# Rotating the next head pair's projection through PSUM banks 3, 7 and 1 in the stick-breaking attention, with a new fill schedule and new waits

A Trainium2 kernel in raw Bass, reviewed for correctness before it was run.

## The reference

~~~python
import jax, jax.numpy as jnp
from jax import lax
import numpy as np
D_MODEL = 1024
BATCH = 1
SEQ = 1024
DEPTH = 2
CHUNK = 64
Q_BLOCK = 2 * CHUNK
N_MIXERS = 2
CONV_WIDTH = 3
MIX_WIDTH = D_MODEL
SB_HEADS = 16
SB_HEAD_DIM = MIX_WIDTH // SB_HEADS
N_MEM = 256
MEM_HEADS = 4
MEM_HEAD_DIM = 128
MEM_WIDTH = MEM_HEADS * MEM_HEAD_DIM
IN_WIDTH = 3 * MIX_WIDTH + MEM_WIDTH
OUT_WIDTH = MIX_WIDTH + MEM_WIDTH
D_FF = -(-(8 * D_MODEL) // (3 * 256)) * 256
N_CONV_LAYERS = (DEPTH + N_MIXERS - 1) // N_MIXERS
EPS = 1e-6
kernel_name = "hybrid_shortconv_stickbreaking_memxattn"
def rmsnorm(x, g):
    xf = x.astype(jnp.float32)
    y = xf * lax.rsqrt(jnp.mean(xf * xf, axis=-1, keepdims=True) + EPS)
    return (y * g.astype(jnp.float32)).astype(x.dtype)
def short_conv_mixer(b_gate, c_gate, u, w_conv):
    y = c_gate * u
    y = lax.conv_general_dilated(
        y, w_conv[:, None, :].astype(y.dtype),
        window_strides=(1,),
        padding=[(CONV_WIDTH - 1, 0)],
        dimension_numbers=("NWC", "WIO", "NWC"),
        feature_group_count=y.shape[-1])
    return b_gate * y
def stick_breaking_attention(q, k, v):
    b, h, s, dh = q.shape
    n_blk = s // Q_BLOCK
    scale = dh ** -0.5
    kf = k.astype(jnp.float32)
    vf = v.astype(jnp.float32)
    q_blocks = q.astype(jnp.float32).reshape(b, h, n_blk, Q_BLOCK, dh).transpose(2, 0, 1, 3, 4)
    key_pos = jnp.arange(s)
    def block(args):
        qb, t0 = args
        t = t0 + jnp.arange(Q_BLOCK)
        mask = key_pos[None, :] < t[:, None]
        z = jnp.einsum("bhqd,bhkd->bhqk", qb, kf) * scale
        log_keep = jnp.where(mask, jax.nn.log_sigmoid(-z), 0.0)
        later = lax.cumsum(log_keep, axis=3, reverse=True) - log_keep
        log_a = jax.nn.log_sigmoid(z) + later
        a = jnp.where(mask, jnp.exp(log_a), 0.0)
        return jnp.einsum("bhqk,bhkd->bhqd", a, vf)
    out = lax.map(block, (q_blocks, jnp.arange(n_blk) * Q_BLOCK))
    return out.transpose(1, 2, 0, 3, 4).reshape(b, h, s, dh).astype(q.dtype)
def memory_cross_attention(q, mem_kv, g_q, g_k):
    b, s, _ = q.shape
    m = mem_kv.shape[1]
    k, v = jnp.split(mem_kv, 2, axis=-1)
    qh = rmsnorm(q.reshape(b, s, MEM_HEADS, MEM_HEAD_DIM), g_q)
    kh = rmsnorm(k.reshape(b, m, MEM_HEADS, MEM_HEAD_DIM), g_k)
    vh = v.reshape(b, m, MEM_HEADS, MEM_HEAD_DIM)
    scores = jnp.einsum("bshd,bmhd->bhsm", qh, kh).astype(jnp.float32) * (MEM_HEAD_DIM ** -0.5)
    p = jax.nn.softmax(scores, axis=-1).astype(vh.dtype)
    o = jnp.einsum("bhsm,bmhd->bshd", p, vh)
    return o.reshape(b, s, MEM_WIDTH)
def setup_inputs(seed: int = 0) -> dict:
    key = jax.random.key(seed)
    ks = jax.random.split(key, 13)
    f32 = jnp.float32
    x = jax.random.normal(ks[0], (BATCH, SEQ, D_MODEL), f32)
    mem = jax.random.normal(ks[1], (BATCH, N_MEM, D_MODEL), f32)
    w_in = jax.random.normal(ks[2], (DEPTH, D_MODEL, IN_WIDTH), f32) * D_MODEL ** -0.5
    w_out = jax.random.normal(ks[3], (DEPTH, OUT_WIDTH, D_MODEL), f32) * OUT_WIDTH ** -0.5
    w_mem_kv = jax.random.normal(ks[4], (DEPTH, D_MODEL, 2 * MEM_WIDTH), f32) * D_MODEL ** -0.5
    w_conv = jax.random.normal(ks[5], (N_CONV_LAYERS, CONV_WIDTH, MIX_WIDTH), f32) * CONV_WIDTH ** -0.5
    w_ffn_in = jax.random.normal(ks[6], (DEPTH, D_MODEL, 2 * D_FF), f32) * D_MODEL ** -0.5
    w_ffn_out = jax.random.normal(ks[7], (DEPTH, D_FF, D_MODEL), f32) * D_FF ** -0.5
    g_mix = 1.0 + 0.02 * jax.random.normal(ks[8], (DEPTH, D_MODEL), f32)
    g_mem = 1.0 + 0.02 * jax.random.normal(ks[9], (DEPTH, D_MODEL), f32)
    g_ffn = 1.0 + 0.02 * jax.random.normal(ks[10], (DEPTH, D_MODEL), f32)
    g_q = 1.0 + 0.02 * jax.random.normal(ks[11], (DEPTH, MEM_HEAD_DIM), f32)
    g_k = 1.0 + 0.02 * jax.random.normal(ks[12], (DEPTH, MEM_HEAD_DIM), f32)
    return {"x": x, "mem": mem, "w_in": w_in, "w_out": w_out, "w_mem_kv": w_mem_kv,
            "w_conv": w_conv, "w_ffn_in": w_ffn_in, "w_ffn_out": w_ffn_out,
            "g_mix": g_mix, "g_mem": g_mem, "g_ffn": g_ffn, "g_q": g_q, "g_k": g_k}
def reference(x, mem, w_in, w_out, w_mem_kv, w_conv, w_ffn_in, w_ffn_out,
              g_mix, g_mem, g_ffn, g_q, g_k):
    b, s, _ = x.shape
    for i in range(DEPTH):
        h = rmsnorm(x, g_mix[i])
        proj = h @ w_in[i]
        p0, p1, p2 = jnp.split(proj[..., :3 * MIX_WIDTH], 3, axis=-1)
        q_mem = proj[..., 3 * MIX_WIDTH:]
        if i % N_MIXERS == 0:
            mixed = short_conv_mixer(p0, p1, p2, w_conv[i // N_MIXERS])
        else:
            def heads(t):
                return t.reshape(b, s, SB_HEADS, SB_HEAD_DIM).transpose(0, 2, 1, 3)
            o = stick_breaking_attention(heads(p0), heads(p1), heads(p2))
            mixed = o.transpose(0, 2, 1, 3).reshape(b, s, MIX_WIDTH)
        mem_kv = rmsnorm(mem, g_mem[i]) @ w_mem_kv[i]
        mem_out = memory_cross_attention(q_mem, mem_kv, g_q[i], g_k[i])
        x = x + jnp.concatenate([mixed, mem_out], axis=-1) @ w_out[i]
        h = rmsnorm(x, g_ffn[i])
        gate, up = jnp.split(h @ w_ffn_in[i], 2, axis=-1)
        x = x + (jax.nn.silu(gate) * up) @ w_ffn_out[i]
    return x
_drawn_inputs = setup_inputs
def setup_inputs(seed=0):
    import zlib
    import numpy as np
    out = dict(_drawn_inputs(seed))
    spreads = {}
    factors = {'g_mem': 8.0, 'g_ffn': 3.366, 'g_q': 8.0, 'g_k': 8.0}
    for name, (base, spread) in spreads.items():
        noise = np.random.default_rng([zlib.crc32(name.encode()), seed]).standard_normal(out[name].shape)
        drawn = base * np.exp(spread * noise) if base else spread * noise
        out[name] = __import__('jax').numpy.asarray(drawn.astype(out[name].dtype))
    for name, factor in factors.items():
        out[name] = (out[name] * factor).astype(out[name].dtype)
    return out
~~~

## The kernel before

This version passed the check below.

Parts that the change does not touch are left out, as marked.

~~~python
from contextlib import ExitStack
import numpy as np
import concourse.bass as bass
from concourse import mybir
F32 = mybir.dt.float32
F32R = mybir.dt.float32r
ALU = mybir.AluOpType
ACT = mybir.ActivationFunctionType
AX_X = mybir.AxisListType.X
P = 128
SEQ, DM, LAYERS = 1024, 1024, 2
KB = DM // P
HALF = 512
NMEM, MHEADS = 256, 4
SHEAD = 64
FF = 2816
FBLK = FF // P
PAIRS = FBLK - 3
TURNS = (PAIRS - 2) // 2
PRODUCTS = 7
CHUNK = FBLK // 2
DOWN_UNITS = 2 * KB
EPS = 1e-6
UCOLS = KB * P
WSLOTS = 3
MASKED = -1.0e30
A_UNITS = 2 * MHEADS
B_UNITS = MHEADS
C_UNITS = 3 * KB
E_UNITS = 3 * (KB // 2)
LEAD = 3
F_UNITS = 2 * LEAD
LAYER_UNITS = B_UNITS + C_UNITS + E_UNITS + F_UNITS
UNITS = LAYERS * (A_UNITS + LAYER_UNITS)
# ... lines 35 to 59 left out
def trunk(nc, xT, memT, wpack, vectors, out):
# ... lines 61 to 76 left out
    PAIR_SLABS, DOWN_SLABS = KB * UNITS, KB * UNITS + 2 * KB * PAIRS * LAYERS
    def slabs(first, n):
        return wpack[bass.ds(first, n)].rearrange("a d -> (a d)").rearrange("(q d) -> q d", q=P)
    with ExitStack() as ctx:
        arena_bytes = (nc.sbuf_usable_end - nc.sbuf_base) // 32 * 32 - 32
        arena = ctx.enter_context(nc.sbuf_tensor("arena", [P, arena_bytes // 4], F32))
# ... lines 83 to 91 left out
        def sem(name):
            return ctx.enter_context(nc.semaphore(name))
        x = place("x", [P, KB, SEQ], F32)
        xg_hi = place("xg_hi", [P, KB, SEQ], F32R)
        xg_lo = place("xg_lo", [P, KB, SEQ], F32R)
        raw, w_hi, w_lo, slot_at = [], [], [], []
        for s in range(WSLOTS):
            slot_at.append(cursor[0])
            raw.append(place(f"raw{s}", [P, UCOLS], F32))
            w_hi.append(place(f"w_hi{s}", [P, UCOLS], F32R))
            w_lo.append(place(f"w_lo{s}", [P, UCOLS], F32R))
        R = place("R", [P, SEQ], F32)
        ident = place("ident", [P, P], F32)
# ... lines 105 to 126 left out
        Z = cursor[0]
# ... lines 128 to 153 left out
        ME = Z + 48 * K1 + 32
# ... lines 155 to 176 left out
        XH, XL = 32 * K1, 64 * K1
        TILE_AT = [(Z, Z + 8 * K1), (Z + 16 * K1, Z + 24 * K1), (Z + 32 * K1, Z + 40 * K1)] + \
# ... lines 179 to 198 left out
        ACT_AT = [(Z + 8 * j * K1, Z + (8 * j + 4) * K1) for j in range(6)] + \
# ... lines 200 to 202 left out
        STAGE_AT = [Z + (48 + 4 * j) * K1 for j in range(5)] + [at + 4 * j * K1 for j in (5, 6, 7) for at in (XH, XL)]
        stage = [place(f"stage{j}", [P, SEQ], F32, STAGE_AT[j]) for j in range(CHUNK)]
        ps = ctx.enter_context(nc.psum_tensor("ps", [P, 8, HALF], F32))
        def banks(b, n=2):
            return ps[:, b:b + n, :].rearrange("p a c -> p (a c)")
        d_kv = nc.dram_tensor("d_kv", (LAYERS, 4, P, MHEADS * NMEM), F32R, kind="Internal").ap()
        d_me = nc.dram_tensor("d_me", (P, MHEADS, SEQ), F32, kind="Internal").ap()
        d_mix = nc.dram_tensor("d_mix", (KB - 1, P, SEQ), F32, kind="Internal").ap()
        d_act = nc.dram_tensor("d_act", (FBLK, P, SEQ), F32, kind="Internal").ap()
        d_x = nc.dram_tensor("d_x", (P, KB, SEQ), F32, kind="Internal").ap()
# ... lines 213 to 277 left out
        keep_ready = sem("keep_ready")
        sig_ready = sem("sig_ready")
        scanned = sem("scanned")
        a_ready = sem("a_ready")
# ... lines 282 to 331 left out
        GATED, STORED = LEAD + 2 * PAIRS, (LEAD - 1 + PAIRS, 1 + PAIRS)
        def granule_source(i, p, q):
            return tsum[:, q // 4, :] if q in (1, 4) else quads[i][p][:, (0, 0, 1, 3, 1, 2, 1)[q], :]
        STAGED = (5, 5, 4) + (1,) * (CHUNK - 3)
        def stage_of(i, c, j):
            s = j if c else j % 3
            return s, 16 * (STAGED[s] * (i + 1) if c else STAGED[s] * i + j // 3 + 1)
        def tile_source(q):
            k0, h = {0: (0, 0), 1: (0, 1), 3: (4, 0), 4: (0, 0), 5: (0, 1), 6: (4, 1)}[q]
            return x[:, k0:k0 + 4, ln[h]]
        def pair_loads(i, c):
            return 16 * (((PAIRS + 1) // 2, PAIRS // 2)[c % 2] * i + c // 2 + 1)
        def act_tile(j):
            return (0, 0, 1, 1, 2, 2, 3, 3, 4, 4, 5)[j]
        def split_order(nu):
            if nu == 2:
                return [(m, h) for m in (5, 6, 0, 1, 2, 3, 4, 7) for h in range(2)]
            if nu % 2 == 0:
                return [(m, h) for m in range(KB) for h in range(2)]
            return [(m, h) for h in range(2) for m in range(KB - 2)] + \
                   [(m, h) for h in range(2) for m in (KB - 2, KB - 1)]
        def split_count(nu, m, h):
            return 2 * KB * nu + split_order(nu).index((m, h)) + 1
        def head_place(hh, par):
            rows = slice(0, SHEAD), slice(SHEAD, P)
            return (1 + par if hh else 0), rows[hh], rows[1 - hh]
        def key_count(r, t):
            return 2 * P * t + (r + 1) * P
        def chunk_cols(t, c):
            return 3 * P if c == t else 4 * P
        CHUNKS_BEFORE = [sum(j % 4 + 1 for j in range(it)) for it in range(9)]
        ITEMS, ROWS, CHUNKS = 8, 16, CHUNKS_BEFORE[8]
        FILL = [(3, 3), (2, 2, 2), (4, 1, 1, 1), (0, 2, 1, 1, 1), (3, 3), (2, 2, 2), (4, 2, 1, 1), (0, 4, 0, 0, 0)]
        assert sum(map(sum, FILL)) == 6 * KB
        ENDS = {}
        steps = 0
        for it, counts in enumerate(FILL):
            for place_, n in enumerate(counts):
                for piece in range(6):
                    if steps < KB * (piece + 1) <= steps + n:
                        ENDS[it, place_] = piece
                steps += n
        assert len(ENDS) == 6
        ln = slice(0, HALF), slice(HALF, SEQ)
        mix_order = [(m, h) for h in range(2) for m in range(KB - 1)] + [(KB - 1, h) for h in range(2)]
        BATCHES = 4 * MHEADS
        @block.sync
        def _(sp):
            for name, src in vectors:
                dst = {"gain": gain, "taps": taps, "g_heads": g_heads}[name]
                sp.dma_start(dst[:], src).then_inc(consts_in, 16)
            for s in range(WSLOTS):
                sp.dma_start(raw[s][:], slabs(KB * s, KB)).then_inc(raw_landed[s], 16)
                if s == 0:
                    for h in range(2):
                        sp.dma_start(mem[:, 4 * h:4 * h + 4, :], memT[:, 4 * h:4 * h + 4, :]).then_inc(mem_in[h], 16)
            def load(u, more=0):
                s = u % WSLOTS
                sp.wait_ge(w_lo_ready, more + (u - WSLOTS + 1))
                sp.dma_start(raw[s][:], slabs(more * KB + KB * u, KB)).then_inc(raw_landed[s], 16)
            def ffn(i):
                u0, f0, v0 = base["F", i]
                nu = 2 * i + 1
# ... lines 395 to 471 left out
        def _(pool):
# ... lines 473 to 507 left out
            for i in range(LAYERS):
# ... lines 509 to 516 left out
                if i % 2 == 1:
# ... lines 518 to 523 left out
                    def weigh(row, par, r, t):
                        n = key_count(r, t)
                        pool.wait_ge(scanned, row + 1)
                        pool.wait_ge(sig_ready, row + 1)
                        pool.tensor_tensor(sig[:, par, r, 0:n - 1], sig[:, par, r, 0:n - 1],
                                           keep[:, par, r, 1:n], ALU.mult).then_inc(a_ready, 1)
                    def pair(hp, last):
                        for it in range(ITEMS):
                            if not (last and it == ITEMS - 1):
                                for r in range(1 if last else 2):
                                    weigh(hp * ROWS + (2 * (it + 1) + r), (it + 1) % 2, r, (it + 1) % 4)
                            if not last:
                                rows = slice(it // 4 * SHEAD, (it // 4 + 1) * SHEAD)
                                toks = slice(it % 4 * 2 * P, (it % 4 + 1) * 2 * P)
                                pool.wait_ge(o_sum_ready, hp * ITEMS + (it + 1))
                                pool.dma_start(d_mix[bass.ds(hp, 1), rows, toks].rearrange("a p c -> (a p) c"),
                                               o_sum[rows, it % 2, :]).then_inc(so_stored[it % 2], 16)
                            elif it == 1:
                                for p in range(2):
                                    pool.wait_ge(so_stored[p], 16 * ITEMS // 2 * (KB - 1))
# ... lines 544 to 580 left out
                for c in range(2):
                    for j in range(CHUNK):
                        if c == 0:
                            if j == 0:
                                pool.wait_ge(g_lo_ready, p0 + PRODUCTS * PAIRS)
                                for h in range(2):
                                    pool.wait_ge(act_stored[h], 16 * (STORED[h] * (i + 1) - 8))
                            elif j > 2:
                                pool.wait_ge(act_lo_ready, FBLK * i + j - 2)
                        elif j < 3:
                            pool.wait_ge(act_lo_ready, FBLK * i + (10, 11, 11)[j])
                        elif j == 3:
                            for h in range(2):
                                pool.wait_ge(act_stored[h], 16 * STORED[h] * (i + 1))
                        elif j == 5:
                            pool.wait_ge(product_done, p0 + PRODUCTS * PAIRS)
                        s = stage_of(i, c, j)[0]
                        pool.dma_start(stage[s][:], d_act[CHUNK * c + j]).then_inc(stage_landed[s], 16)
        @block.scalar
        def _(act):
            def prep(u, more=0, rounds=0):
# ... lines 602 to 605 left out
                if u >= WSLOTS:
                    act.wait_ge(w_used, more + (u - WSLOTS + 1))
                act.activation(w_hi[s][:], raw[s][:], ACT.Copy).then_inc(w_hi_ready, 1)
            def split(nu, m, h):
                i, g = nu // 2, 2 * (nu % 2)
                if nu == 0:
                    act.wait_ge(x_in, 32)
                elif nu == 2:
                    act.wait_ge(act_lo_ready, FBLK)
                    if m < 5:
# ... lines 616 to 687 left out
            for i in range(LAYERS):
# ... lines 689 to 760 left out
                else:
                    def sigmoids(row, par, r, t):
# ... lines 763 to 765 left out
                        act.activation(keep[:, par, r, 0:n], z, ACT.Sigmoid, scale=-1.0).then_inc(keep_ready, 1)
                        act.activation(sig[:, par, r, 0:n], z, ACT.Sigmoid).then_inc(sig_ready, 1)
                    def project(hp, to, piece, b=7):
                        if piece < 4:
                            act.wait_ge(evacuated, hp * 6 + (v0 + piece + 1))
# ... lines 771 to 822 left out
                    for piece in (6, 7):
                        project(0, 0, piece, piece)
                    act.wait_ge(me_stored, 16 * MHEADS)
                    pair(0, 0, False, first=True)
# ... lines 827 to 875 left out
                def whole_tile(q):
                    if q == 1:
                        act.wait_ge(mixed, 4 * i + 2)
                    elif q == 2:
                        act.wait_ge(mixed, 4 * i + 3)
                    elif q in (3, 4, 5):
                        act.wait_ge(xg_step, 3 * i + q - 2)
                    else:
# ... lines 884 to 895 left out
                def granule(q, d, c):
# ... lines 897 to 900 left out
                    if c > 0:
                        act.wait_ge(product_done, d * (2 * PRODUCTS) + (p0 + PRODUCTS * (c - 1) + q + 1))
                    elif q < 6:
                        act.wait_ge(w_used, u0 + F_UNITS - 2 + q // 3)
                    else:
# ... lines 906 to 949 left out
                def convert(c, j):
                    s, landed = stage_of(i, c, j)
                    act.wait_ge(stage_landed[s], landed)
                    if c == 0:
                        act.wait_ge(product_done, p0 + PRODUCTS * (PAIRS - 1) + act_tile(j) + 1)
                    elif j < CHUNK - 1:
                        act.wait_ge(act_free, (CHUNK - 1) * i + j + 1)
                    else:
# ... lines 958 to 991 left out
        def _(dve):
            def prep(u, more=0, rounds=0):
# ... lines 994 to 996 left out
                dve.wait_ge(w_hi_ready, more + (u + 1))
                dve.tensor_tensor(w_lo[s][:], raw[s][:], fp(w_hi[s][:]), ALU.subtract
                                  ).then_inc(w_lo_ready, 1)
            def split(nu, m, h):
# ... lines 1001 to 1079 left out
            for i in range(LAYERS):
# ... lines 1081 to 1189 left out
                else:
                    def scan(row, par, r, t):
# ... lines 1192 to 1194 left out
                        dve.tensor_tensor_scan(k, k, k, 1.0, ALU.mult, ALU.bypass).then_inc(scanned, 1)
                    def project(hp, piece, b=7):
                        part, h = piece // 2, piece % 2
                        if h == 0:
# ... lines 1199 to 1205 left out
                        if part == 0:
                            dve.scalar_tensor_tensor(tf[:, ln[h]], ps[:, b, :], float(SHEAD) ** -0.5,
                                                     R[:, ln[h]], ALU.mult, ALU.mult).then_inc(evacuated, 1)
                        else:
                            scaled(tf[:, ln[h]], b, h)
                    def lo_part(hp, to, piece):
                        part, half = piece // 2, ln[piece % 2]
                        for hh in range(2):
                            slot, rows, twin = head_place(hh, to)
                            hi, lo = ((sq[rows, slot, half], sq[twin, slot, half]),
                                      (sk[rows, slot, half], sk_lo[slot][rows, half]))[part]
                            dve.wait_ge(sqk_hi_ready, hp * 12 + ((2, 4)[part] * piece - 4 * part + hh + 1))
                            dve.tensor_tensor(lo, tf[rows, half], fp(hi), ALU.subtract).then_inc(sqk_lo_ready, 1)
                    def values(hp, to, n, b=7):
                        blocks = slice(4 * n, 4 * n + 4)
                        dve.wait_ge(vT_hi_ready, hp * 2 + (n + 1))
                        dve.tensor_tensor(sv[:, to, blocks, :, SHEAD:], ps[:, b, :].rearrange(
                            "p (b h c) -> p b h c", b=4, h=2), fp(sv[:, to, blocks, :, 0:SHEAD]), ALU.subtract
                                          ).then_inc(vT_lo_ready, 1)
                    def chunk(hp, it, c):
                        n, w = CHUNKS_BEFORE[it] + c, chunk_cols(it % 4, c)
                        dve.wait_ge(aT_hi_ready, hp * CHUNKS + (n + 1))
                        dve.tensor_tensor(aT_lo[:, n % 2].rearrange("p a c -> p (a c)")[:, 0:w], ps[:, 4 + n % 2, 0:w],
                                          fp(aT_hi[:, n % 2].rearrange("p a c -> p (a c)")[:, 0:w]), ALU.subtract
                                          ).then_inc(aT_lo_ready, 1)
                    def pair(hp, par, last, first=False):
                        for it in range(ITEMS):
                            t, hh = it % 4, it // 4
                            def finished(n):
                                if not last and (it, n) in ENDS:
                                    project(hp + 1, ENDS[it, n])
                            if last and it == ITEMS - 1:
                                for c in range(min(t + 1, 2)):
                                    chunk(hp, it, c)
                            if not (last and it == ITEMS - 1):
                                for r in range(2):
                                    row, n = hp * ROWS + (2 * (it + 1) + r), key_count(r, (it + 1) % 4)
                                    scan(row, (it + 1) % 2, r, (it + 1) % 4)
                                    if r == 0:
                                        for c in range(min(t + 1, 2)):
                                            chunk(hp, it, c)
                                    if last and r == 1:
                                        dve.wait_ge(scanned, row + 1)
                                        dve.wait_ge(sig_ready, row + 1)
                                        own = sig[:, (it + 1) % 2, r, 0:n - 1]
                                        dve.tensor_tensor(own, own, keep[:, (it + 1) % 2, r, 1:n], ALU.mult
                                                          ).then_inc(a_ready, 1)
                                    finished(r)
                            if not last and it in (0, 3, 7):
                                prep(u0 + 5 + (it + 1) // 4, hp * 3)
                            if not last and it in (4, 5):
                                lo_part(hp + 1, 1 - par, it - 2)
                            for c in range(2, t + 1):
                                finished(c)
                                chunk(hp, it, c)
                                if it == ITEMS - 1 and not last:
                                    values(hp + 1, 1 - par, c - 2)
                            if t >= 1:
                                finished(t + 1)
                            rows = slice(hh * SHEAD, (hh + 1) * SHEAD)
                            if last:
                                dst = mx[rows, KB - 1, t * 2 * P:(t + 1) * 2 * P]
                            else:
                                dst = o_sum[rows, it % 2, :]
                                if not (first and it < 2):
                                    dve.wait_ge(so_stored[it % 2], hp * (8 * ITEMS) + 16 * (it // 2))
                            dve.wait_ge(o_low_ready, hp * ITEMS + (it + 1))
                            dve.tensor_tensor(dst, ps[0:SHEAD, 6, 0:2 * P], o_low[rows, :], ALU.add
                                              ).then_inc(o_sum_ready, 1)
                            if not last and it in (1, 2):
                                lo_part(hp + 1, 1 - par, it - 1)
                    for piece in range(6):
                        if piece in (0, 2, 4):
                            prep(u0 + 2 + piece // 2)
                        project(0, piece, piece)
                        if piece == 2:
                            dve.memset(fp(sk_lo[0][SHEAD:P, :]), 0.0).then_inc(zeros_made, 1)
# ... lines 1283 to 1489 left out
        def _(pe):
            def three(out, whi, wlo, mhi, mlo, start, stop, chained=False):
                pe.matmul(out, whi, mhi, start=start, stop=False, skip_group_check=chained)
                pe.matmul(out, whi, mlo, start=False, stop=False, skip_group_check=chained)
                return pe.matmul(out, wlo, mhi, start=False, stop=stop, skip_group_check=chained)
            def unit(u, more, bank_of, waits, first=None, halves=(0, 1), ks=range(KB)):
                s = u % WSLOTS
                pe.wait_ge(w_lo_ready, more + (u + 1))
                for h in halves:
                    if waits[h] is not None:
                        pe.wait_ge(evacuated, waits[h])
                    for k in ks:
                        if first is not None:
                            pe.wait_ge(xg_lo_ready, split_count(first, k, h))
                        c = slice(k * P, (k + 1) * P)
                        last = three(ps[:, bank_of(h), :], w_hi[s][:, c], w_lo[s][:, c],
                                     xg_hi[:, k, ln[h]], xg_lo[:, k, ln[h]], k == 0, k == KB - 1)
                    if KB - 1 in ks:
# ... lines 1508 to 1518 left out
            def memory_keys(i, n):
# ... lines 1520 to 1522 left out
                for k in range(KB):
                    if n == 0:
                        pe.wait_ge(mg_lo_ready, KB * i + k + 1)
                    c = slice(k * P, (k + 1) * P)
                    last = three(ps[:, n, 0:NMEM], w_hi[s][:, c], w_lo[s][:, c], mg_hi[i][:, k, :], mg_lo[i][:, k, :],
                                 k == 0, k == KB - 1)
                last.then_inc(w_used, 1)
# ... lines 1530 to 1539 left out
            for i in range(LAYERS):
# ... lines 1541 to 1552 left out
                for g in range(2):
                    for n in range(2):
# ... lines 1555 to 1557 left out
                        for mb in range(2):
                            tok = slice(mb * P, (mb + 1) * P)
                            for k in range(4):
                                c = slice(k * 2 * P, (k + 1) * 2 * P)
                                last = three(ps[:, 6 - 2 * g + mb, 0:2 * P], mg_hi[i][:, 4 * n + k, tok],
                                             mg_lo[i][:, 4 * n + k, tok], w_hi[s][:, c], w_lo[s][:, c],
                                             n == 0 and k == 0, n == 1 and k == 3)
                        last.then_inc(w_used, 1)
# ... lines 1566 to 1571 left out
            for i in range(LAYERS):
# ... lines 1573 to 1582 left out
                def scores(n):
# ... lines 1584 to 1591 left out
                    for j in range(2):
                        tok = slice((2 * (n % 4) + j) * P, (2 * (n % 4) + j + 1) * P)
                        last = three(ps[:, 4 + b, j * NMEM:(j + 1) * NMEM], q_hi[:, h % 2, tok], q_lo[:, h % 2, tok],
                                     k_hi[:, ks], k_lo[:, ks], True, True)
                    last.then_inc(scores_full, 1)
# ... lines 1597 to 1608 left out
                def attended(n):
# ... lines 1610 to 1614 left out
                    for mb in range(2):
                        last = three(ps[:, 2, 0:2 * P], v_hi[:, mb, hs], v_lo[:, mb, hs],
                                     pT_hi[:, b, mb, :], pT_lo[:, b, mb, :], mb == 0, mb == 1)
                    last.then_inc(mo_full, 1)
                def quarter_unit(h, q):
# ... lines 1620 to 1625 left out
                    for k in range(4 * (q % 2), 4 * (q % 2) + 4):
                        c = slice(k * P, (k + 1) * P)
                        last = three(ps[:, half, :], w_hi[s][:, c], w_lo[s][:, c],
                                     xg_hi[:, k, ln[half]], xg_lo[:, k, ln[half]], k == 0, k == KB - 1)
                    if q % 2 == 1:
# ... lines 1631 to 1652 left out
                for n in range(BATCHES):
# ... lines 1654 to 1660 left out
                    if n < 6:
                        quarter_unit(2 + (n + 2) // 4, (n + 2) % 4)
                    elif n < 14:
                        h, q = (n - 6) // 4, (n - 6) % 4
                        if q == 0:
# ... lines 1666 to 1668 left out
                        for k in (2 * q, 2 * q + 1):
                            c = slice(k * P, (k + 1) * P)
                            last = three(ps[:, h, :], w_hi[s][:, c], w_lo[s][:, c],
                                         xg_hi[:, k, ln[h]], xg_lo[:, k, ln[h]], k == 0, k == KB - 1)
                        if q == 3:
# ... lines 1674 to 1676 left out
                pe.wait_ge(evacuated, v0)
                pe.wait_ge(mo_ready, BATCHES * (i + 1))
                if i % 2 == 0:
                    for j in (1, 2):
                        unit(u0 + j, 0, lambda h: 2 * j + h, (None, None))
                    with pe.Fori(1, KB) as b:
                        for j in range(3):
                            v = b * 6 + (v0 + 2 * j - 5)
                            unit(u0 + j, b * 3, lambda h: 2 * j + h, (v, v + 1))
                else:
                    def z(row, par, hh, r, t, first):
                        if not first:
                            pe.wait_ge(sig_ready, row - 1)
                        slot = head_place(hh, par)[0]
                        q = slice((2 * t + r) * P, (2 * t + r + 1) * P)
                        n = key_count(r, t)
                        for c in range(0, n, HALF):
                            w = min(HALF, n - c)
                            o = ps[:, 2 * r + c // HALF, :]
                            final = c + w == n
                            pe.matmul(o[:, 0:w], sq[:, slot, q], sk[:, slot, c:c + w], start=True, stop=False)
                            pe.matmul(o[:, 0:w], sq[:, slot, q], sk_lo[slot][:, c:c + w], start=False, stop=not final)
                        pe.matmul(o[:, w - P:w], ident_r[:], mask_r[:], start=False, stop=True).then_inc(z_full, 1)
                    def project(hp, piece, ks=range(KB), first=False):
                        part, h = piece // 2, piece % 2
                        s = (u0 + part) % WSLOTS
                        if 0 in ks:
                            if h == 0:
                                pe.wait_ge(w_lo_ready, hp * 3 + (u0 + part + 1))
                            if not first:
                                pe.wait_ge(evacuated, hp * 6 + (v0 + piece))
                                if piece == 0:
                                    pe.wait_ge(vT_lo_ready, hp * 2)
                        for k in ks:
                            c = slice(k * P, (k + 1) * P)
                            last = three(ps[:, piece if first else 7, :], w_hi[s][:, c], w_lo[s][:, c],
                                         xg_hi[:, k, ln[h]], xg_lo[:, k, ln[h]], k == 0, k == KB - 1)
                            if k == KB - 1:
                                last.then_inc(bank_full if h == 0 else w_used, 1)
                    def turn_values(hp, n, b0=7):
                        pe.wait_ge(evacuated, hp * 6 + (v0 + 6))
                        if n == 1 and b0 == 7:
                            pe.wait_ge(vT_lo_ready, hp * 2 + 1)
                        for b in range(4):
                            tok = slice((4 * n + b) * P, (4 * n + b + 1) * P)
                            last = pe.transpose(ps[:, b0, b * P:(b + 1) * P], tf[:, tok], ident[:])
                        last.then_inc(vT_full, 1)
                    def turn(hp, it, c, par, first):
                        n = CHUNKS_BEFORE[it] + c
                        if c == 0:
                            pe.wait_ge(a_ready, hp * ROWS + (2 * it + 2))
                        if not (first and n < 2):
                            pe.wait_ge(aT_lo_ready, hp * CHUNKS + (n - 1))
                        at = ((0, 0), (0, 1), (1, 1)) if c == it % 4 else ((0, 0), (0, 1), (1, 0), (1, 1))
                        for j, (kk, r) in enumerate(at):
                            k = 2 * c + kk
                            last = pe.transpose(ps[:, 4 + n % 2, j * P:(j + 1) * P],
                                                sig[:, it % 2, r, k * P:(k + 1) * P], ident[:])
                        last.then_inc(aT_full, 1)
                    def weighted(hp, it, c, par, first):
                        n, t = CHUNKS_BEFORE[it] + c, it % 4
                        pe.wait_ge(aT_lo_ready, hp * CHUNKS + (n + 1))
                        if c == 0 and not (first and it == 0):
                            pe.wait_ge(o_sum_ready, hp * ITEMS + it)
                        for kk in range(2):
                            v = sv[:, par, 2 * c + kk, it // 4, :]
                            edge = c == t and kk == 1
                            o = ps[:, 6, P:2 * P] if edge else ps[:, 6, 0:2 * P]
                            cols = slice(0, P) if edge else slice(0, 2 * P)
                            pe.matmul(o, v, aT_hi[:, n % 2, kk, cols], start=(c == 0 and kk == 0), stop=False)
                            last = pe.matmul(o, v, aT_lo[:, n % 2, kk, cols], start=False, stop=edge)
                        last.then_inc(pv_done, 1)
                    def pair(hp, par, last, first=False):
                        steps = [0]
                        def fill(n):
                            while n > 0 and not last:
                                piece, k = divmod(steps[0], KB)
                                k1 = min(k + n, KB)
                                project(hp + 1, piece, range(k, k1))
                                steps[0] += k1 - k
                                n -= k1 - k
                        for it in range(ITEMS):
                            t = it % 4
                            if it == ITEMS - 1 and first:
                                pe.wait_ge(zeros_made, 3)
                            if it == ITEMS - 1 and not last:
                                pe.wait_ge(sqk_lo_ready, hp * 8 + 16)
                                pe.wait_ge(sqk_hi_ready, hp * 12 + 24)
                            for r in range(2):
                                if it < ITEMS - 1:
                                    z(hp * ROWS + (2 * (it + 1) + r), par, (it + 1) // 4, r, (it + 1) % 4,
                                      False)
                                elif not last:
                                    z(hp * ROWS + (ROWS + r), 1 - par, 0, r, 0, False)
                                if r == 0:
                                    for c in range(min(t + 1, 2)):
                                        turn(hp, it, c, par, first)
                                fill(FILL[it][r])
                            if it == 0:
                                pe.wait_ge(vT_lo_ready, hp * 2 + 2)
                            for c in range(t + 1):
                                if c > 0:
                                    fill(FILL[it][c + 1])
                                    if it == ITEMS - 1 and not last and c % 2 == 1:
                                        turn_values(hp + 1, c // 2)
                                weighted(hp, it, c, par, first)
                                if c + 2 <= t:
                                    turn(hp, it, c + 2, par, first)
                    for piece in range(2, 6):
                        if piece == 5:
                            pe.wait_ge(sqk_lo_ready, 8)
                            pe.wait_ge(sqk_hi_ready, 12)
                            pe.wait_ge(zeros_made, 2)
                            for r in range(2):
                                z(r, 0, 0, r, 0, True)
                        project(0, piece, first=True)
                    for n in range(2):
                        turn_values(0, n, 6 + n)
                    pair(0, 0, False, first=True)
                    with pe.Fori(0, KB // 2 - 1) as d:
# ... lines 1797 to 1801 left out
                def out_pair(pm, first):
                    for ks in (range(KB - 1), range(KB - 1, KB)) if first else (range(KB),):
                        for a in range(2):
# ... lines 1805 to 1807 left out
                            for h in range(2):
                                if not first:
                                    pe.wait_ge(evacuated, pm * 4 + (v0 + 2 * a + h - 3))
                                for k in ks:
                                    if first and a == 0:
                                        pe.wait_ge(mx_lo_ready, 2 * KB * i + mix_order.index((k, h)) + 1)
                                    c = slice(k * P, (k + 1) * P)
                                    last = three(ps[:, 2 * a + h, :], w_hi[s][:, c], w_lo[s][:, c],
                                                 xg_hi[:, k, ln[h]], xg_lo[:, k, ln[h]], k == 0, False)
                            if KB - 1 in ks:
# ... lines 1818 to 1822 left out
                    for a in range(2):
                        for h in range(2):
                            for k in range(MHEADS):
                                c = slice((2 * k + a) * P, (2 * k + a + 1) * P)
                                last = three(ps[:, 2 * a + h, :], w_hi[s][:, c], w_lo[s][:, c],
                                             me_hi[:, k, ln[h]], me_lo[:, k, ln[h]], False, k == MHEADS - 1)
                            last.then_inc(w_used if a == 1 and h == 1 else bank_full, 1)
# ... lines 1830 to 1850 left out
                for k in range(KB):
                    c = slice(k * P, (k + 1) * P)
                    for h in range(2):
                        last = three(ps[:, 6 + h, :], w_hi[s][:, c], w_lo[s][:, c],
                                     xg_hi[:, k, ln[h]], xg_lo[:, k, ln[h]], k == 0, k == KB - 1)
                        if k == KB - 1:
# ... lines 1857 to 1859 left out
                def product(q, d, c, b, start):
                    pe.wait_ge(tile_ready, PRODUCTS * i + q + 1)
                    pe.wait_ge(g_lo_ready, d * (2 * PRODUCTS) + (p0 + PRODUCTS * c + q + 1))
                    for k in range(4):
                        cols = slice(k * P, (k + 1) * P)
                        last = three(ps[:, b, :], g_hi[i][q][:, cols], g_lo[i][q][:, cols],
                                     tile_hi[q][:, k, :], tile_lo[q][:, k, :], start and k == 0, k == 3, True)
                    last.then_inc(product_done, 1)
# ... lines 1868 to 1887 left out
                for t in range(DOWN_UNITS):
# ... lines 1889 to 1899 left out
                    for n, j in enumerate(order):
# ... lines 1901 to 1903 left out
                        for h in range(2):
                            last = three(ps[:, b + h, :], d_hi[i][t % 2][:, cols], d_lo[i][t % 2][:, cols],
                                         act_hi[j][:, ln[h]], act_lo[j][:, ln[h]], n == 0, n == CHUNK - 1)
                            if n == CHUNK - 1:
# ... lines 1908 to 1912 left out
def kernel(x, mem, w_in, w_out, w_mem_kv, w_conv, w_ffn_in, w_ffn_out, g_mix, g_mem, g_ffn, g_q, g_k):
# ... lines 1914 to 1928 left out
    ap = {n: nc.dram_tensor(n, a.shape, F32, kind="ExternalInput").ap() for n, a in arrays.items()}
    out = nc.dram_tensor("out", (P, KB, SEQ), F32, kind="ExternalOutput").ap()
# ... lines 1931 to 1935 left out
~~~

## The change

While one head pair runs, the tensor engine fills gaps with the next pair's six q/k/v projection pieces. All six pieces used to share bank 7, so each waited for the evacuation of the one before. The change uses the fact that score rows of 512 keys or fewer leave banks 1 and 3 free: pieces 0 to 5 now go to banks 3, 7, 1, 3, 7, 1. `FILL` is rebalanced to match those windows, and waits on `sig_ready`, `evacuated` and `vT_lo_ready` guard each change of a bank's owner.

~~~diff
--- before.py
+++ after.py
@@ -360,9 +360,10 @@
         def chunk_cols(t, c):
             return 3 * P if c == t else 4 * P
         CHUNKS_BEFORE = [sum(j % 4 + 1 for j in range(it)) for it in range(9)]
         ITEMS, ROWS, CHUNKS = 8, 16, CHUNKS_BEFORE[8]
-        FILL = [(3, 3), (2, 2, 2), (4, 1, 1, 1), (0, 2, 1, 1, 1), (3, 3), (2, 2, 2), (4, 2, 1, 1), (0, 4, 0, 0, 0)]
+        FILL = [(4, 4), (2, 2, 1), (3, 1, 1, 1), (0, 2, 1, 1, 1), (4, 4), (2, 2, 1), (3, 1, 1, 1), (1, 4, 0, 0, 0)]
+        PIECE_BANK = (3, 7, 1, 3, 7, 1)
         assert sum(map(sum, FILL)) == 6 * KB
         ENDS = {}
         steps = 0
         for it, counts in enumerate(FILL):
@@ -1232,9 +1233,9 @@
                         for it in range(ITEMS):
                             t, hh = it % 4, it // 4
                             def finished(n):
                                 if not last and (it, n) in ENDS:
-                                    project(hp + 1, ENDS[it, n])
+                                    project(hp + 1, ENDS[it, n], PIECE_BANK[ENDS[it, n]])
                             if last and it == ITEMS - 1:
                                 for c in range(min(t + 1, 2)):
                                     chunk(hp, it, c)
                             if not (last and it == ITEMS - 1):
@@ -1703,14 +1704,21 @@
                         if 0 in ks:
                             if h == 0:
                                 pe.wait_ge(w_lo_ready, hp * 3 + (u0 + part + 1))
                             if not first:
-                                pe.wait_ge(evacuated, hp * 6 + (v0 + piece))
-                                if piece == 0:
+                                if piece % 3 == 0:
+                                    pe.wait_ge(sig_ready, hp * ROWS + ROWS // 2 * (piece // 3))
+                                    if piece == 0:
+                                        pe.wait_ge(evacuated, hp * 6 + v0)
+                                elif piece == 1:
                                     pe.wait_ge(vT_lo_ready, hp * 2)
+                                elif piece == 4:
+                                    pe.wait_ge(evacuated, hp * 6 + (v0 + 2))
+                                else:
+                                    pe.wait_ge(sig_ready, hp * ROWS + (ROWS // 2 * (piece // 3) - 1 - ROWS // 2))
                         for k in ks:
                             c = slice(k * P, (k + 1) * P)
-                            last = three(ps[:, piece if first else 7, :], w_hi[s][:, c], w_lo[s][:, c],
+                            last = three(ps[:, piece if first else PIECE_BANK[piece], :], w_hi[s][:, c], w_lo[s][:, c],
                                          xg_hi[:, k, ln[h]], xg_lo[:, k, ln[h]], k == 0, k == KB - 1)
                             if k == KB - 1:
                                 last.then_inc(bank_full if h == 0 else w_used, 1)
                     def turn_values(hp, n, b0=7):
@@ -1762,8 +1770,10 @@
                             if it == ITEMS - 1 and not last:
                                 pe.wait_ge(sqk_lo_ready, hp * 8 + 16)
                                 pe.wait_ge(sqk_hi_ready, hp * 12 + 24)
                             for r in range(2):
+                                if not last and (it, r) in ((1, 1), (5, 0), (5, 1)):
+                                    pe.wait_ge(evacuated, hp * 6 + (v0 + 6 + (1 if it == 1 else 3 + r)))
                                 if it < ITEMS - 1:
                                     z(hp * ROWS + (2 * (it + 1) + r), par, (it + 1) // 4, r, (it + 1) % 4,
                                       False)
                                 elif not last:
~~~

## The check

The check is the build for the chip, then a run in the instruction-level simulator with its race detector on. The run must end, and the outputs must be finite and agree with the reference within bounds. The ways it can end:

A. it passes
B. a data race: two accesses to the same memory (SBUF, PSUM or DRAM) that nothing orders, a PSUM bank conflict among them
C. a semaphore race: a wait that different increments can meet, or an increment or clear that is not ordered with a wait and can change what the wait sees
D. deadlock or hang: instructions wait on each other for ever, whether the build finds the cycle, the simulator stops, or the run times out
E. NaN or inf turns up in an output or on the way
F. wrong values: finite, but they differ from the reference by more than the check allows
G. a read of memory that was never written or still holds another tile's data, or an access out of bounds
H. the build refuses the kernel: no space, an operand or instruction that the hardware rules do not allow, or a check of the builder such as low-precision accumulation
I. the chip stops the program with an error

## The review, before the run

**Bank windows.** `z` writes `ps[:, 2 * r + c // HALF, :]` with `n = 256t + 128(r+1)`. For t = 0 and 1 only banks 0 and 2 are touched; for t = 2 and 3 banks 1 and 3 are used too. Item `it` issues the scores of item `it + 1`, so banks 1 and 3 are needed by scores issued at it = 1, 2, 5 and 6.

**Schedule.** The cumulative `FILL` is 8, 13, 19, 24, 32, 37, 43, 48, so the assert on 48 holds. The ends are piece 0 at (0,1), 1 at (2,0), 2 at (3,4), 3 at (4,1), 4 at (6,0) and 5 at (7,1), which is six entries. DVE evacuates from `PIECE_BANK[ENDS[it, n]]`, the bank PE wrote.

**Waits before scores reclaim a bank.**
- At (1,1) PE waits for `evacuated` ≥ 6hp+v0+7, so piece 0 has left bank 3.
- At (5,0) it waits for +9 (piece 2, bank 1), and at (5,1) for +10 (piece 3, bank 3). These are right.
- At (1,0), bank 1 last held an earlier piece, covered by piece 0's `evacuated` wait, or in the last pair by the `evacuated` wait of `turn_values` before it.

**Waits before a piece takes a bank.** `fill` calls `project(hp + 1, piece, range(k, k1))`, so inside `project` the name `hp` is the running pair plus one. Call the running pair h.
- Piece 1: `vT_lo_ready` ≥ 2(h+1), so pair h's values have left bank 7. Right.
- Piece 4: `evacuated` ≥ 6(h+1)+v0+2, so piece 1 has left bank 7. Right.
- Piece 2: 16(h+1)−9 = 16h+7, so row 6 of this pair has been read from bank 1. Right.
- Piece 5: 16(h+1)−1 = 16h+15, so row 14 has been read. Right.
- Pieces 0 and 3: `pe.wait_ge(sig_ready, hp * ROWS + ROWS // 2 * (piece // 3))` gives 16h+16 and 16h+24. Bank 3 needs only 16h (the previous pair's row 15) and 16h+8 (this pair's row 7). The count is a whole pair too high, since no `ROWS` is subtracted here.

**Can 16h+16 be reached?** Take h = 0. Before `pair(0, …)` PE has issued z rows 0 and 1. At it = 0, r = 0 it issues row 2 and the turn, then `fill(4)` calls `project(1, 0, range(0, 4))`. That contains k = 0, so PE waits for `sig_ready` ≥ 16.

ACT increments `sig_ready` once per row after reading that row's z. Only rows 0 to 2 exist, so it can reach 3. Row 3 comes after this fill in PE's own stream, and row 15 is issued at it = 6.

An earlier surplus in `sig_ready` is excluded. `weigh` relies on `pool.wait_ge(sig_ready, row + 1)` and `z` on `row - 1`, so the semaphore counts rows from zero. PE therefore waits for work that stands behind it in its own queue. ACT then starves for row 3 and DVE's `scan` and Pool's `weigh` follow. Nothing else can release PE. Piece 3 has the same error.

**Checked and sound.**
- `tf` reuse: `lo_part` for pieces 0 to 3 runs at the ends of it = 1 and 2 and inside it = 4 and 5. Each is before the same half of `tf` is overwritten by piece 2, 3, 4 or 5.
- Weight slots: the preps at it = 0, 3 and 7 still follow the last use of the slot they refill.
- `turn_values` waits for piece 5 through `evacuated` ≥ 6(h+1)+v0+6 and keeps bank 7, which piece 4 has left by then.
- ACT's `project` reads a PSUM bank only for the value pieces, inside `pair` still bank 7.
- Shapes, dtypes and arithmetic are unchanged; only the PSUM bank index differs.
- Code before the first pair is untouched, so no race or refusal should appear ahead of the stall.

Least trust: the `sig_ready` wait under `if piece % 3 == 0`.

Chances: A 3%, B 2%, C 1%, D 92%, E 0.5%, F 0.5%, G 0.5%, H 0.4%, I 0.1%.

Forecast: D

## The result

The version deadlocked.

~~~text
DeadlockException: Deadlock detected!
simulate(): machine quiescent with 19 timeline(s) still parked — deadlock:
  core 0 I-11387: parked on SemWait { wait: SyncWait { sync_type: semaphore, id: 169, ant_name: Some("sig_ready"), wait_mode: sem_ge_imm, wait_value: Some(16), wait_reg: None }, receive_overhead_ns: 12 }
  core 0 I-15499: parked on SemWait { wait: SyncWait { sync_type: semaphore, id: 110, ant_name: Some("w_lo_ready"), wait_mode: sem_ge_reg, wait_value: None, wait_reg: Some("SP_tmp_462") }, receive_overhead_ns: 0 }
  core 0 I-2562: parked on SemWait { wait: SyncWait { sync_type: semaphore, id: 167, ant_name: Some("z_full"), wait_mode: sem_ge_imm, wait_value: Some(4), wait_reg: None }, receive_overhead_ns: 8 }
  core 0 I-2563: parked on DeviceAcquire { device: Engine { engine: Activation, component: WAIT_STAGE }, role: OTHER, parts: DeviceParts { mask: 65535, mode: 0 } }
  core 0 I-2565: parked on DeviceAcquire { device: Engine { engine: Activation, component: WAIT_STAGE }, role: OTHER, parts: DeviceParts { mask: 65535, mode: 0 } }
  core 0 I-5549: parked on SemWait { wait: SyncWait { sync_type: semaphore, id: 168, ant_name: Some("keep_ready"), wait_mode: sem_ge_imm, wait_value: Some(4), wait_reg: None }, receive_overhead_ns: 7 }
  core 0 I-5551: parked on DeviceAcquire { device: Engine { engine: DVE, component: WAIT_STAGE }, role: OTHER, parts: DeviceParts { mask: 65535, mode: 0 } }
  core 0 I-5553: parked on DeviceAcquire { device: Engine { engine: DVE, component: WAIT_STAGE }, role: OTHER, parts: DeviceParts { mask: 65535, mode: 0 } }
  core 0 I-5555: parked on DeviceAcquire { device: Engine { engine: DVE, component: WAIT_STAGE }, role: OTHER, parts: DeviceParts { mask: 65535, mode: 0 } }
  core 0 I-5557: parked on DeviceAcquire { device: Engine { engine: DVE, component: WAIT_STAGE }, role: OTHER, parts: DeviceParts { mask: 65535, mode: 0 } }
  core 0 I-5559: parked on DeviceAcquire { device: Engine { engine: DVE, component: WAIT_STAGE }, role: OTHER, parts: DeviceParts { mask: 65535, mode: 0 } }
  core 0 I-5561: parked on DeviceAcquire { device: Engine { engine: DVE, component: WAIT_STAGE }, role: OTHER, parts: DeviceParts { mask: 65535, mode: 0 } }
  core 0 I-5563: parked on DeviceAcquire { device: Engine { engine: DVE, component: WAIT_STAGE }, role: OTHER, parts: DeviceParts { mask: 65535, mode: 0 } }
  core 0 I-5565: parked on DeviceAcquire { device: Engine { engine: DVE, component: WAIT_STAGE }, role: OTHER, parts: DeviceParts { mask: 65535, mode: 0 } }
  core 0 I-557
~~~

## The repair

A later version passed the same check. Against the failing version:

~~~diff
--- before.py
+++ after.py
@@ -1692,35 +1692,37 @@
                         q = slice((2 * t + r) * P, (2 * t + r + 1) * P)
                         n = key_count(r, t)
                         for c in range(0, n, HALF):
                             w = min(HALF, n - c)
                             o = ps[:, 2 * r + c // HALF, :]
                             final = c + w == n
                             pe.matmul(o[:, 0:w], sq[:, slot, q], sk[:, slot, c:c + w], start=True, stop=False)
                             pe.matmul(o[:, 0:w], sq[:, slot, q], sk_lo[slot][:, c:c + w], start=False, stop=not final)
                         pe.matmul(o[:, w - P:w], ident_r[:], mask_r[:], start=False, stop=True).then_inc(z_full, 1)
-                    def project(hp, piece, ks=range(KB), first=False):
+                    def project(hp, piece, ks=range(KB), first=False, start=False):
                         part, h = piece // 2, piece % 2
                         s = (u0 + part) % WSLOTS
                         if 0 in ks:
                             if h == 0:
                                 pe.wait_ge(w_lo_ready, hp * 3 + (u0 + part + 1))
                             if not first:
+                                free = hp * ROWS + (ROWS // 2 * (piece // 3) - ROWS)
                                 if piece % 3 == 0:
-                                    pe.wait_ge(sig_ready, hp * ROWS + ROWS // 2 * (piece // 3))
                                     if piece == 0:
                                         pe.wait_ge(evacuated, hp * 6 + v0)
+                                    if piece == 3 or not start:
+                                        pe.wait_ge(sig_ready, free)
                                 elif piece == 1:
                                     pe.wait_ge(vT_lo_ready, hp * 2)
                                 elif piece == 4:
                                     pe.wait_ge(evacuated, hp * 6 + (v0 + 2))
                                 else:
-                                    pe.wait_ge(sig_ready, hp * ROWS + (ROWS // 2 * (piece // 3) - 1 - ROWS // 2))
+                                    pe.wait_ge(sig_ready, free + (ROWS // 2 - 1))
                         for k in ks:
                             c = slice(k * P, (k + 1) * P)
                             last = three(ps[:, piece if first else PIECE_BANK[piece], :], w_hi[s][:, c], w_lo[s][:, c],
                                          xg_hi[:, k, ln[h]], xg_lo[:, k, ln[h]], k == 0, k == KB - 1)
                             if k == KB - 1:
                                 last.then_inc(bank_full if h == 0 else w_used, 1)
                     def turn_values(hp, n, b0=7):
                         pe.wait_ge(evacuated, hp * 6 + (v0 + 6))
                         if n == 1 and b0 == 7:
@@ -1754,19 +1756,19 @@
                             pe.matmul(o, v, aT_hi[:, n % 2, kk, cols], start=(c == 0 and kk == 0), stop=False)
                             last = pe.matmul(o, v, aT_lo[:, n % 2, kk, cols], start=False, stop=edge)
                         last.then_inc(pv_done, 1)
                     def pair(hp, par, last, first=False):
                         steps = [0]
                         def fill(n):
                             while n > 0 and not last:
                                 piece, k = divmod(steps[0], KB)
                                 k1 = min(k + n, KB)
-                                project(hp + 1, piece, range(k, k1))
+                                project(hp + 1, piece, range(k, k1), start=first)
                                 steps[0] += k1 - k
                                 n -= k1 - k
                         for it in range(ITEMS):
                             t = it % 4
                             if it == ITEMS - 1 and first:
                                 pe.wait_ge(zeros_made, 3)
                             if it == ITEMS - 1 and not last:
                                 pe.wait_ge(sqk_lo_ready, hp * 8 + 16)
                                 pe.wait_ge(sqk_hi_ready, hp * 12 + 24)
~~~

## Which parts matter

Each of these was run through the same check:

- only the part of the repair at lines 1701 to 1701 (from `def project(hp, piece, ks=range(KB), first=False):`) of the failing version: deadlocked, as before
- the repair without its part at lines 1717 to 1717 (from `pe.wait_ge(sig_ready, hp * ROWS + (ROWS // 2 * (piece // 3) - 1 - ROWS`) of the failing version: passed the check
- the repair without its part at lines 1763 to 1763 (from `project(hp + 1, piece, range(k, k1))`) of the failing version: passed the check

## Why

**The fault.** The changed line is `pe.wait_ge(sig_ready, hp * ROWS + ROWS // 2 * (piece // 3))`, under `if piece % 3 == 0`. `fill` calls `project(hp + 1, piece, range(k, k1))`, so inside `project` the name `hp` is one more than the running pair. Call the running pair h. The line then asks for 16h+16 before piece 0 and 16h+24 before piece 3. Bank 3 needs only 16h and 16h+8, because its last score readers are the previous pair's row 15 and this pair's row 7.

**Order of events, h = 0.** PE issues z rows 0 and 1 before `pair(0, 0, False, first=True)`. At it = 0, r = 0, it issues z row 2 and the turn. `fill(FILL[0][0])` follows with n = 4. It starts at step 0, so it runs piece 0 from k = 0 and meets the wait for 16. z row 3 is the r = 1 trip of the same loop and stands later in PE's code. PE is the waiter. ACT is the only incrementer shown, and it raises `sig_ready` once per row after z of that row. With three rows issued the count can reach 3 and no more.

**Match with the tool.** The message shows `sig_ready` parked with `wait_value: Some(16)`. It also shows `z_full` parked at 4, with the Activation wait stage queued behind it, and `keep_ready` parked at 4, with the DVE wait stage queued behind it. Both fours are row 3. The tool does not name the engine of the first line. Other code can also wait for `sig_ready` to reach 16, such as `weigh` at row 15 or `z` at row 17. All of that needs rows far beyond row 3, so the parked wait is the one in `project`. The `w_lo_ready` line carries an SP register. It is most likely a later weight load starved by the stall, but its trip cannot be counted.

**The repair.** It defines `free = hp * ROWS + (ROWS // 2 * (piece // 3) - ROWS)` and waits for `free`. That gives 16h for piece 0 and 16h+8 for piece 3. Both values are reached by rows issued earlier in PE's own stream. This is a cure, because the wait now names the rows that last used the bank.

**What the runs decide.**
- The signature at line 1701 alone still deadlocked, so it cures nothing.
- Leaving out the part at line 1717 passed. Old and new forms both give 16h+7 for piece 2 and 16h+15 for piece 5, so that part only restates the count.
- Leaving out the part at line 1763 passed. `start` then stays False, and in the first pair piece 0 waits for 0, which is always met. The `start` exemption is therefore not needed.
- What remains is the definition of `free` and the replaced `sig_ready` wait. No run tried these by themselves.

**Not settled.** No run shows piece 3 stalling, because piece 0 stops the kernel first; its arithmetic is wrong in the same way. The corrected waits also look redundant. Before piece 0, z row 16h+2 has already waited for `sig_ready` ≥ 16h+1, and before piece 3, z row 16h+10 has waited for 16h+9. Simply deleting the faulty line is not run.

## On a chip

It would hang a chip too: the PE wait can be met only by work that stands behind it in PE's own instruction stream. This rests on the code and on the Trainium skill page "Debugging Trainium Hangs", which names an unsatisfiable set of semaphore waits as a cause of kernel hangs. No chip run is shown.

## The review in hindsight

The forecast was D, and the cause it named fits the parked waits the tool reported. The deciding step was to treat `hp` inside `project` as the running pair plus one and put numbers in: "The count is a whole pair too high, since no `ROWS` is subtracted here." The review compared it with the sibling wait for pieces 2 and 5, which does come out right at 16h+7 and 16h+15. It then placed the wait between z row 2 and z row 3 in PE's order and concluded that `sig_ready` "can reach 3". The parked values 16, 4 and 4 agree with this.

One thing was left unsaid. The `z` just before each of these two fills already waits for `sig_ready` ≥ 16h+1 and 16h+9, so by the same arithmetic the two waits under suspicion were not needed for bank 3 at all. This does not touch the forecast. The claim that Pool's `weigh` starves as well is not visible in the printed part of the message, which is cut off.

## What to carry to other kernels

When a helper is called with a shifted index such as `hp + 1`, rewrite each semaphore count inside it in terms of the caller's index before judging it. Then check that no increment the wait counts depends on work issued later in the waiting engine's own stream. In a change that moves buffers to other banks, compare sibling waits term by term: here the `sig_ready` wait for pieces 2 and 5 subtracted `1 + ROWS // 2` and came out right, while the one for pieces 0 and 3 subtracted nothing and was `ROWS` too high. Try the first trip with real numbers, since the stall appeared before the fourth score row was issued.
